# A change to a kernel

A Trainium2 kernel in raw Bass. Each change is traced through the code before it is run; then its result is given, and at the end why.

## The inputs

From the reference program:

~~~python
D_MODEL = 1024
BATCH = 1
SEQ = 1024
DEPTH = 1
MLA_HEADS = 8
Q_LORA_RANK = 256
KV_LORA_RANK = 128
QK_NOPE_DIM = 64
QK_ROPE_DIM = 32
V_HEAD_DIM = 64
ROPE_THETA = 10000.0
Q_BLOCK = 128
SSM_GROUP = 16
SSM_GROUPS = 32
SSM_WIDTH = SSM_GROUP * SSM_GROUPS
SSM_STATE = 64
DT_MIN = 0.001
DT_MAX = 0.1
D_FF = 2816
FFN_RES = 0.5
EPS = 1e-6
N_BRANCH = 2
MAX_POS_OFFSET = 4096
OFF_CQ = 0
OFF_CKV = OFF_CQ + Q_LORA_RANK
OFF_KR = OFF_CKV + KV_LORA_RANK
OFF_U = OFF_KR + QK_ROPE_DIM
OFF_GA = OFF_U + SSM_WIDTH
OFF_GS = OFF_GA + D_MODEL
IN_PROJ = OFF_GS + D_MODEL
kernel_name = "hybrid_mla_s5_macaron_encoder"
~~~

The reference program's inputs, by name, type and shape:

~~~text
x: float32 [1, 1024, 1024]
positions: int32 [1, 1024]
ffn1_norm: float32 [1, 1024]
ffn1_w_gate: float32 [1, 1024, 2816]
ffn1_w_up: float32 [1, 1024, 2816]
ffn1_w_down: float32 [1, 2816, 1024]
mix_norm: float32 [1, 1024]
w_in: float32 [1, 1024, 2976]
q_norm: float32 [1, 256]
w_uq: float32 [1, 256, 768]
kv_norm: float32 [1, 128]
w_ukv: float32 [1, 128, 1024]
w_o_attn: float32 [1, 512, 1024]
ssm_lambda_re: float32 [1, 2, 32, 64]
ssm_lambda_im: float32 [1, 2, 32, 64]
ssm_log_dt: float32 [1, 2, 32]
ssm_b_re: float32 [1, 2, 32, 64, 16]
ssm_b_im: float32 [1, 2, 32, 64, 16]
ssm_c_re: float32 [1, 2, 32, 16, 64]
ssm_c_im: float32 [1, 2, 32, 16, 64]
ssm_d: float32 [1, 512]
w_glu: float32 [1, 512, 1024]
b_glu: float32 [1, 1024]
w_o_ssm: float32 [1, 512, 1024]
w_out: float32 [1, 1024, 1024]
ffn2_norm: float32 [1, 1024]
ffn2_w_gate: float32 [1, 1024, 2816]
ffn2_w_up: float32 [1, 1024, 2816]
ffn2_w_down: float32 [1, 2816, 1024]
final_norm: float32 [1024]
~~~

## The kernel

This version passes the check below. Parts that the changes do not touch are left out, as marked.

~~~python
import math
from contextlib import ExitStack
import numpy as np
import concourse.bass as bass
from concourse import mybir
F32 = mybir.dt.float32
F32R = mybir.dt.float32r
I32 = mybir.dt.int32
ALU = mybir.AluOpType
ACT = mybir.ActivationFunctionType
AX = mybir.AxisListType
def two_pi_parts():
    rest, parts = 2 * math.pi, []
    for _ in range(3):
# ... lines 15 to 18 left out
P = 128
SEQ = 1024
D = 1024
F = 2816
ST = SEQ // P
KT = D // P
# ... lines 25 to 29 left out
def three_passes(pe, out, lhs_hi, lhs_lo, rhs_hi, rhs_lo, first, last):
    pe.matmul(out, lhs_hi, rhs_hi, start=first, stop=False)
    pe.matmul(out, lhs_hi, rhs_lo, start=False, stop=False)
    return pe.matmul(out, lhs_lo, rhs_hi, start=False, stop=last)
class Phase(ExitStack):
    def __init__(self, nc):
        super().__init__()
        self.taken = []
        def clear():
            if self.taken:
                nc.clear_and_free_semaphores(self.taken)
                nc.all_engine_barrier()
        self.callback(clear)
def semaphores(nc, ctx, tag):
    def sem(name):
        ctx.taken.append(nc.alloc_semaphore(f"{tag}_{name}"))
        return ctx.taken[-1]
    return sem
class Chain:
    def __init__(self, eng, s, n=0):
        self.eng, self.s, self.n = eng, s, n
# ... lines 51 to 61 left out
def reduce_angle(link, ang, turns, tmp, quarter):
    dve = link.eng
    link(dve.tensor_scalar(turns, ang, 1.0 / (2 * math.pi), quarter, ALU.mult, ALU.add))
    link(dve.tensor_scalar(turns, turns, ROUND, None, ALU.add))
    link(dve.tensor_scalar(turns, turns, ROUND, None, ALU.subtract))
    for part in TWO_PI_PARTS:
        link(dve.scalar_tensor_tensor(out=ang, in0=turns, scalar=-part, in1=ang, op0=ALU.mult, op1=ALU.add))
    if quarter:
# ... lines 70 to 110 stand in the diff
            pe.wait_ge(self.read[n % 2], n // 2)
# ... lines 112 to 118 stand in the diff
    def __init__(self, nc, ctx, tag, jobs, lhs, psum):
        sb = lambda n, s, d=F32: ctx.enter_context(nc.sbuf_tensor(f"{tag}_{n}", s, d))
        sem = semaphores(nc, ctx, tag)
        self.jobs, self.lhs, self.psum = jobs, lhs, psum
        self.raw = [sb(f"raw{i}", [P, HALF]) for i in range(2)]
        self.hi = sb("hi", [P, 2, HALF], F32R)
        self.lo = sb("lo", [P, 2, HALF], F32R)
        self.raw_in = [sem(f"raw_in{i}") for i in range(2)]
        self.hi_done, self.lo_done, self.k_done, self.mm_done, self.read = (sem(n) for n in ("hi_done", "lo_done", "k_done", "mm_done", "read"))
    def units(self):
        return [(j, k) for j in range(len(self.jobs)) for k in range(self.jobs[j][0].shape[0] // P)]
    def load(self, sp, n):
        units = self.units()
        w, parts, width = self.jobs[units[n][0]]
        k = units[n][1]
        if n >= 2:
            sp.wait_ge(self.lo_done, n - 1)
        for at, cols in parts:
            sp.dma_start(self.raw[n % 2][:, at:at + cols.stop - cols.start], w[k * P:(k + 1) * P, cols]).then_inc(self.raw_in[n % 2], 16)
# ... lines 138 to 140 left out
    def high(self, act, n):
        units = self.units()
        if n >= len(units):
            return
        width = self.jobs[units[n][0]][2]
        act.wait_ge(self.raw_in[n % 2], self.arrived(n))
        if n >= 2:
            act.wait_ge(self.k_done, n - 1)
        act.copy(self.hi[:, n % 2, 0:width], self.raw[n % 2][:, 0:width]).then_inc(self.hi_done, 1)
    def low(self, eng, n):
        units = self.units()
        if n >= len(units):
            return
        width = self.jobs[units[n][0]][2]
        eng.wait_ge(self.hi_done, n + 1)
        if n >= 2:
            eng.wait_ge(self.k_done, n - 1)
        eng.tensor_tensor(self.lo[:, n % 2, 0:width], self.raw[n % 2][:, 0:width], self.hi[:, n % 2, 0:width].bitcast(F32), ALU.subtract).then_inc(self.lo_done, 1)
    def products(self, pe, only=None):
        units = self.units()
        for n, (j, k) in enumerate(units):
# ... lines 162 to 164 left out
            last = k == w.shape[0] // P - 1
            pe.wait_ge(self.lo_done, n + 1)
            for m in range(ST):
                if k == 0 and j:
                    pe.wait_ge(self.read, (j - 1) * ST + m + 1)
                hi, lo = self.lhs(j, k, m)
                mm = three_passes(pe, self.psum[:, m, 0:width], hi, lo, self.hi[:, n % 2, 0:width], self.lo[:, n % 2, 0:width], k == 0, last)
                if m == ST - 1:
                    mm.then_inc(self.k_done, 1)
                elif last:
                    mm.then_inc(self.mm_done, 1)
    def wait_bank(self, eng, j, m):
        if m < ST - 1:
            eng.wait_ge(self.mm_done, j * (ST - 1) + m + 1)
        else:
            eng.wait_ge(self.k_done, sum(1 for u in self.units() if u[0] <= j))
class Norm:
    def __init__(self, nc, ctx, tag, gain, rows, ident, nT_hi, nT_lo, psum):
        sb = lambda n, s, d=F32: ctx.enter_context(nc.sbuf_tensor(f"{tag}_{n}", s, d))
        sem = semaphores(nc, ctx, tag)
        self.gain, self.rows, self.ident = gain, rows, ident
        self.hi, self.lo, self.psum = nT_hi, nT_lo, psum
        self.gb = sb("gb", [P, D])
        self.xn = sb("xn", [P, 2, D])
        self.stat = sb("stat", [P, 5, ST])
        self.s_gain, self.s_sq, self.s_var, self.s_sqrt, self.s_rstd = map(sem, ("gain", "sq", "var", "sqrt", "rstd"))
        self.s_xn, self.s_tr, self.s_hi, self.s_lo = map(sem, ("xn", "tr", "nhi", "nlo"))
    def load(self, sp):
        sp.dma_start(self.gb[:], self.gain.rearrange("(a d) -> a d", a=1).broadcast_to([P, D])).then_inc(self.s_gain, 16)
# ... lines 194 to 215 left out
    def dve_low(self, dve, m):
        sl = slice(m * P, (m + 1) * P)
        dve.wait_ge(self.s_hi, m + 1)
        ps = self.psum[:, 2 * (m % 4):2 * (m % 4) + 2, :].rearrange("p a (k s) -> p (a k) s", s=P)
        dve.tensor_tensor(self.lo[:, :, sl], ps, self.hi[:, :, sl].bitcast(F32), ALU.subtract).then_inc(self.s_lo, 1)
# ... lines 221 to 227 left out
    def act_high(self, act):
        for m in range(ST):
            act.wait_ge(self.s_tr, m + 1)
            ps = self.psum[:, 2 * (m % 4):2 * (m % 4) + 2, :].rearrange("p a (k s) -> p (a k) s", s=P)
            act.copy(self.hi[:, :, m * P:(m + 1) * P], ps).then_inc(self.s_hi, 1)
# ... lines 233 to 242 left out
def ffn_phase(nc, tag, gain, w_gate, w_up, w_down, rows, ident, psum, x=None, finish=None):
    NP = F // (2 * P)
    with Phase(nc) as ctx:
        sb = lambda n, s, d=F32: ctx.enter_context(nc.sbuf_tensor(f"{tag}_{n}", s, d))
        sem = semaphores(nc, ctx, tag)
# ... lines 248 to 250 left out
        raw = [sb(f"raw{i}", [P, D]) for i in range(3)]
# ... lines 252 to 259 left out
        raw_in = [sem(f"raw_in{i}") for i in range(3)]
# ... lines 261 to 266 left out
        ps = lambda slot, half: psum[:, 2 * slot + half, :]
# ... lines 268 to 275 left out
        def _(sp):
# ... lines 277 to 280 left out
            def unit(n, slot, src, third):
                if not isinstance(n, int) or n >= 3:
                    sp.wait_ge(w_lo_done, n - 2)
                sp.dma_start(raw[slot][:] if len(src.shape) == 2 else raw[slot][:].rearrange("p (k f) -> p k f", k=KT), src).then_inc(raw_in[slot], 16)
# ... lines 285 to 292 left out
            slot0 = 0
            for t in range(2):
                gu(0, t, 0)
            slot0, slotd = 4 % 3, (4 + 4) % 3
# ... lines 297 to 302 left out
        def split_high(act, slot, n3, dst):
            act.wait_ge(raw_in[slot], n3 * 16)
            act.copy(dst, raw[slot][:]).then_inc(w_hi_done, 1)
        def split_low(dve, slot, n, dst, hi):
            dve.wait_ge(w_hi_done, n + 1)
            dve.tensor_tensor(dst, raw[slot][:], hi.bitcast(F32), ALU.subtract).then_inc(w_lo_done, 1)
        @block.scalar
        def _(act):
# ... lines 311 to 316 left out
            def pair(p, par, first=False, last=False):
                for t in range(2):
# ... lines 319 to 335 left out
                    act.copy(hT_hi[:, par, t, :], h[:, t, :]).then_inc(h_hi_done, 1)
# ... lines 337 to 348 left out
        def _(dve):
# ... lines 350 to 358 left out
            def pair(p, par, first=False, last=False):
                base = p * 6 + 4
                for t in range(2):
                    def low(j):
                        if not last:
                            dve.wait_ge(gu_done, p * 4 + 2 * t + 1 + j)
                            u = 2 * t + j
                            split_low(dve, (u + 4) % 3, base + u, w_lo[:, t, j, :], w_hi[:, t, j, :])
                    low(0)
# ... lines 368 to 370 left out
                    low(1)
                    dve.wait_ge(h_hi_done, p * 2 + t + 1)
                    dve.tensor_tensor(hT_lo[:, par, t, :], h[:, t, :], hT_hi[:, par, t, :].bitcast(F32), ALU.subtract).then_inc(h_lo_done, 1)
# ... lines 374 to 388 left out
        def _(pe):
            norm.pe(pe)
            pe.wait_ge(norm.s_lo, ST)
            def gate_up(p):
                for t in range(2):
                    for j in range(2):
# ... lines 395 to 401 left out
                        for half in range(2):
                            for k in range(KT):
                                mm = three_passes(pe, ps(2 * t + j, half), w_hi[:, t, j, k * P:(k + 1) * P], w_lo[:, t, j, k * P:(k + 1) * P],
                                                  nT_hi[:, k, half * HALF:(half + 1) * HALF], nT_lo[:, k, half * HALF:(half + 1) * HALF],
                                                  k == 0, k == KT - 1)
                        mm.then_inc(gu_done, 1)
            def down(q, par, last=False):
                pe.wait_ge(h_lo_done, q * 2 + 2)
                pe.wait_ge(w_lo_done, q * 6 + 10 if not last else 4 + 6 * (NP - 1) + 2)
                for m in range(ST):
# ... lines 412 to 417 left out
                    for half in range(2):
                        for t in range(2):
                            mm = three_passes(pe, ps(m % 4, half), hT_hi[:, par, t, m * P:(m + 1) * P], hT_lo[:, par, t, m * P:(m + 1) * P],
                                              d_hi[:, t, half * HALF:(half + 1) * HALF], d_lo[:, t, half * HALF:(half + 1) * HALF],
                                              t == 0, t == 1)
                    mm.then_inc(down_tile, 1)
# ... lines 424 to 442 left out
GROUPS, STATE, SG = 32, 64, 16
T = P // SG
CH = SEQ // T
WIDTH = GROUPS * SG
SLOTS = 2 * T - 1
QR, KVR, NOPE, ROPE, VH, HEADS = 256, 128, 64, 32, 64, 8
OFF_CKV = QR
OFF_KR = OFF_CKV + KVR
OFF_U = OFF_KR + ROPE
# ... lines 452 to 458 stand in the diff
    sb = lambda n, s, d=F32: ctx.enter_context(nc.sbuf_tensor(f"{tag}_{n}", s, d))
    return sb, semaphores(nc, ctx, tag)
def project_phase(nc, w, rows, ident, psum, nT_hi, nT_lo, u, kept, latent_rows):
    with Phase(nc) as ctx:
        sb, sem = tools(nc, ctx, "pj")
        zrow = sb("zrow", [P, ST, ZW])
        norm = Norm(nc, ctx, "pjn", w["mix_norm"][0], rows, ident, nT_hi, nT_lo, psum)
        w_in = w["w_in"][0]
        half = ROPE // 2
        latent = [(0, slice(0, OFF_U)), (OFF_U, slice(OFF_KR + half, OFF_U)), (OFF_U + half, slice(OFF_KR, OFF_KR + half))]
# ... lines 469 to 476 left out
        def _(sp):
            norm.load(sp)
            rp.load(sp, 0)
            rp.load(sp, 1)
            sp.dma_start(kept.rearrange("(m p) d -> p m d", p=P), rows[:]).then_inc(s_kept, 16)
            for n in range(2, NU):
                rp.load(sp, n)
# ... lines 484 to 488 left out
        def _(act):
            norm.act_squares(act, lambda e, m: None)
            norm.act_high(act)
            for j in range(2):
                for k in range(KT):
                    rp.high(act, j * KT + k)
                    if j == 1 and k == 1:
                        for m in range(ST):
                            rp.wait_bank(act, 0, m)
                            act.copy(zrow[:, m, :], psum[:, m, 0:ZW]).then_inc(rp.read, 1)
            for m in range(ST):
                rp.wait_bank(act, 1, m)
                act.copy(u[:, :, m, :], psum[:, m, :].rearrange("p (g i) -> p g i", i=SG)).then_inc(rp.read, 1)
        @block.vector
        def _(dve):
            norm.dve(dve)
            for n in range(NU):
                rp.low(dve, n)
# ... lines 507 to 511 left out
class Gates:
    def __init__(self, nc, ctx, tag, w_in, first, end, nT_hi, nT_lo, psum, gates, sig, room=None):
        sem = semaphores(nc, ctx, tag)
        self.gp = ColumnProduct(nc, ctx, tag, w_in, [OFF_GA + n * P for n in range(first, end)], nT_hi, nT_lo, psum, room=room)
        self.first, self.N, self.gates, self.sig = first, end - first, gates, sig
        self.out = [sem("out0"), sem("out1")]
    def sync(self, sp):
        gp = self.gp
        for n in range(self.N):
            if n + 2 < self.N:
                gp.load(sp, n + 2)
# ... lines 523 to 525 left out
        for i in range(2):
            sp.wait_ge(self.out[i], 16 * len(range(i, self.N, 2)))
    def sigmoid(self, act, n):
        gp = self.gp
        act.wait_ge(gp.mm_done, n + 1)
        if n >= 2:
            act.wait_ge(self.out[n % 2], 16 * (n // 2))
        act.activation(self.sig[:, n % 2, :].rearrange("p (a b) -> p a b", a=2), gp.ps[n % 2], ACT.Sigmoid).then_inc(gp.read[n % 2], 1)
        gp.high(act, n + 2)
def ssm_setup_phase(nc, w, ident, psum, nT_hi, nT_lo, gates, E_mat, C_mat, lam8, Bb, C0, tmp):
    with Phase(nc) as ctx:
        sb, sem = tools(nc, ctx, "sa")
# ... lines 538 to 546 left out
        X = [e.rearrange("p g (t i) -> p g t i", i=SG) for e in E_mat]
        side = Gates(nc, ctx, "g1", w["w_in"][0], 0, GATES_BESIDE_SETUP, nT_hi, nT_lo, psum, gates, sig)
# ... lines 549 to 553 left out
        def _(sp):
            side.gp.load(sp, 0)
            for c, a in enumerate((w["ssm_lambda_re"], w["ssm_lambda_im"])):
                sp.dma_start(lam_raw[:, c, :].rearrange("g (d p) -> g d p", d=2), a[0].rearrange("d g p -> g d p")).then_inc(s["lam"], 16)
            for d in range(2):
                h = slice(64 * d, 64 * d + 64)
                sp.dma_start(ldt[h, :], w["ssm_log_dt"][0, d:d + 1, :].broadcast_to([64, GROUPS])).then_inc(s_ldt, 16)
                for c, a in enumerate((w["ssm_b_re"], w["ssm_b_im"])):
# ... lines 562 to 567 left out
        def _(pe):
            pe.wait_ge(s["lam"], 32)
            for c in range(2):
                mm = pe.transpose(psum[:, 4, c * GROUPS:(c + 1) * GROUPS], lam_raw[:, c, :], ident[0:GROUPS, 0:GROUPS])
            mm.then_inc(s["tr"], 1)
            pe.wait_ge(s["c"], 64)
            for c in range(2):
                for b in range(4):
                    mm = pe.transpose(psum[:, 5 + c, b * P:(b + 1) * P], c_raw[:, c, b, :], ident[:])
                mm.then_inc(s["tr"], 1)
            def turn(c):
# ... lines 579 to 581 left out
                for q in range(8 * c, 8 * c + 8):
                    if q >= 4:
                        pe.wait_ge(s["xe"], q - 3)
                    for g in range(4):
                        mm = pe.transpose(psum[:, 4 + q % 4, g * P:(g + 1) * P], X[c][:, q % 8 * 4 + g, :, :].rearrange("p t i -> p (t i)"), ident[:])
                    mm.then_inc(s["xt"], 1)
# ... lines 588 to 592 left out
        def _(act):
            side.gp.high(act, 0)
            act.wait_ge(s["tr"], 1)
            act.copy(lam[:], psum[:, 4, 0:2 * GROUPS].rearrange("p (c g) -> p c g", c=2)).then_inc(s["mag"], 1)
# ... lines 597 to 602 left out
            act.copy(C0[:, 0].rearrange("p g i -> p (g i)"), psum[:, 5, :]).then_inc(s_negc, 1)
# ... lines 604 to 606 left out
            for n in range(side.N):
                side.sigmoid(act, n)
                if n in TURN_AFTER:
                    c = TURN_AFTER.index(n)
                    for q in range(8 * c, 8 * c + 8):
                        g0 = q % 8 * 4
                        act.wait_ge(s["xt"], q + 1)
                        act.copy(E_mat[c][:, g0:g0 + 4, :], psum[:, 4 + q % 4, :].rearrange("p (g s) -> p g s", g=4)).then_inc(s["xe"], 1)
# ... lines 615 to 702 left out
def ssm_phase(nc, w, rows, rows_at, ident, psum, nT_hi, nT_lo, u, gates, C_mat):
    with ExitStack() as ctx:
        sb = lambda n, s: ctx.enter_context(nc.sbuf_tensor(f"ss_{n}", s, F32))
# ... lines 706 to 712 left out
        UT = common[:].rearrange("p (g c) -> p g c", g=GROUPS)
        with ExitStack() as inner:
            M = inner.enter_context(nc.sbuf_tensor("ss_M", [P, GROUPS, P], F32))
# ... lines 716 to 726 left out
def chunk_matrices(nc, ctx, psum, M, C_mat, Bb, C0, rest):
    sb, sem = tools(nc, ctx, "sc")
# ... lines 729 to 732 left out
    with nc.Block() as block:
        @block.tensor
        def _(pe):
            cm = lambda c, g, t0, t1: C_mat[c][:, g, t0:t1, :].rearrange("p t i -> p (t i)")
            pe.wait_ge(s_bz, 2)
            for g in range(GROUPS):
# ... lines 739 to 742 left out
                for a, b, lhs, rhs in ((0, T - 1, lambda c: Bz[:, 1, c, g, :], lambda c: cm(c, g, 1, T)),
                                       (T - 1, T, lambda c: Bb[:, c, g, :], lambda c: C0[:, c, g, :]),
                                       (T, SLOTS, lambda c: Bz[:, 0, c, g, :], lambda c: cm(c, g, 0, T - 1))):
                    for c in range(2):
                        mm = pe.matmul(out[:, a * SG:b * SG], lhs(c), rhs(c), start=c == 0, stop=c == 1)
                if g % 2:
                    mm.then_inc(s_mm, 1)
        @block.scalar
        def _(act):
            for q in range(GROUPS // 2):
                act.wait_ge(s_mm, q + 1)
                act.copy(kern[:, 2 * q:2 * q + 2, :], psum[0:SG, q % 8, :].rearrange("p (g x) -> p g x", g=2)[:, :, 0:SLOTS * SG]).then_inc(s_cp, 1)
# ... lines 755 to 769 left out
def within_chunks(nc, ctx, w, ident, psum, u, M, UT):
    sb, sem = tools(nc, ctx, "sw")
# ... lines 772 to 774 left out
    with nc.Block() as block:
# ... lines 776 to 779 left out
        def _(pe):
            def inside(q):
# ... lines 782 to 784 left out
                for g in range(4 * q, 4 * q + 4):
                    mm = pe.matmul(psum[:, q % 4, g % 4 * P:(g % 4 + 1) * P], UT[:, g, :], M[:, g, :], start=True, stop=True)
                mm.then_inc(s_y, 1)
            for q in range(NQ):
                if q >= 4:
                    pe.wait_ge(s_utc, q - 3)
                for g in range(4):
                    mm = pe.transpose(psum[:, 4 + q % 4, g * P:(g + 1) * P], u[:, 4 * q + g, :, :].rearrange("p t i -> p (t i)"), ident[:])
                mm.then_inc(s_ut, 1)
# ... lines 794 to 797 left out
        def _(act):
            for q in range(NQ):
                act.wait_ge(s_ut, q + 1)
                act.copy(UT[:, 4 * q:4 * q + 4, :], psum[:, 4 + q % 4, :].rearrange("p (g c) -> p g c", g=4)).then_inc(s_utc, 1)
# ... lines 802 to 811 left out
def scan_chunks(nc, ctx, w, rows, rows_at, psum, nT_hi, nT_lo, gates, E_mat, UT, lam8, H):
    sb, sem = tools(nc, ctx, "sd")
    prod = sb("prod", [P, 2, 2, GROUPS])
    s_e, s_ec, s_mul, s_sum, s_scan = map(sem, ("e", "e_cp", "mul", "sum", "scan"))
    side = Gates(nc, ctx, "g2", w["w_in"][0], GATES_BESIDE_SETUP, 2 * D // P, nT_hi, nT_lo, psum, gates, rows[:, 4:6, :], rows_at)
    NQ = 2 * GROUPS // 4
    with nc.Block() as block:
        @block.sync
        def _(sp):
            side.gp.load(sp, 0)
            side.gp.load(sp, 1)
            side.sync(sp)
        @block.tensor
        def _(pe):
            for q in range(NQ):
# ... lines 827 to 829 left out
                for g in range(4):
                    mm = pe.matmul(psum[:, 4 + q % 4, g * P:(g + 1) * P], E_mat[c][:, g0 + g, :], UT[:, g0 + g, :], start=True, stop=True)
                mm.then_inc(s_e, 1)
            for n in range(side.N):
                side.gp.product(pe, n)
        @block.scalar
        def _(act):
            for q in range(NQ):
                c, g0 = q // 8, q % 8 * 4
                act.wait_ge(s_e, q + 1)
                ps = psum[:, 4 + q % 4, :].rearrange("p (g c) -> p c g", g=4)
                act.copy(H[0:64, 1:CH + 1, c, g0:g0 + 4], ps[0:64]).then_inc(s_ec, 1)
                act.copy(H[64:128, CH:0:-1, c, g0:g0 + 4], ps[64:128]).then_inc(s_ec, 1)
            side.gp.high(act, 0)
            side.gp.high(act, 1)
            for n in range(side.N):
                side.sigmoid(act, n)
        @block.gpsimd
        def _(pool):
            for n in range(side.N):
                side.gp.low(pool, n)
# ... lines 851 to 862 left out
def chunk_outputs(nc, ctx, psum, u, y, H, Hn, C_mat):
    sb, sem = tools(nc, ctx, "se")
    s_fw, s_bw, s_y, s_sum = map(sem, ("forward", "backward", "y", "y_sum"))
    with nc.Block() as block:
        @block.tensor
        def _(pe):
            for q in range(GROUPS // 4):
                pe.wait_ge(s_fw, q // 2 * 2 + 2)
                pe.wait_ge(s_bw, q // 2 * 2 + 2)
                for g in range(4 * q, 4 * q + 4):
                    for c in range(2):
                        mm = pe.matmul(psum[:, q, g % 4 * P:(g % 4 + 1) * P], Hn[c][:, g, :], C_mat[c][:, g].rearrange("p t i -> p (t i)"), start=c == 0, stop=c == 1)
                mm.then_inc(s_y, 1)
# ... lines 876 to 890 left out
        def _(act):
            for b in range(GROUPS // 8):
                for c in range(2):
                    act.copy(Hn[c][0:64, 8 * b:8 * b + 8, :].rearrange("p g c -> p c g"), H[0:64, 0:CH, c, 8 * b:8 * b + 8]).then_inc(s_fw, 1)
            for b in range(GROUPS // 8):
                act.wait_ge(s_sum, 2 * b + 2)
                act.activation(u[:, 8 * b:8 * b + 8].rearrange("p g t i -> p (g t i)"), y[:, 8 * b:8 * b + 8, :].rearrange("p a b -> p (a b)"), ACT.Gelu_apprx_tanh)
def glu_phase(nc, w, rows, ident, psum, y, gates, partial, kept):
    with Phase(nc) as ctx:
        sb, sem = tools(nc, ctx, "gl")
        NB = WIDTH // P
        yT_hi, yT_lo = sb("yT_hi", [P, NB, SEQ], F32R), sb("yT_lo", [P, NB, SEQ], F32R)
        sT_hi, sT_lo = sb("sT_hi", [P, NB, SEQ], F32R), sb("sT_lo", [P, NB, SEQ], F32R)
        bias = sb("bias", [P, 2 * NB])
# ... lines 905 to 912 stand in the diff
        two = lambda ap: ap.rearrange("p (a b) -> p a b", a=2)
        NT = 2 * NB
        yb = y[:].rearrange("p g t i -> p (g t i)").rearrange("p (b t c) -> p b t c", b=NB, t=T)
        dest = lambda a, b, tq: a[:, b, :].rearrange("p (c t) -> p t c", t=T)[:, 4 * tq:4 * tq + 4, :]
        bank = lambda n: psum[:, 4 + n % 4, :].rearrange("p (t c) -> p t c", t=4)
        @block.sync
        def _(sp):
            sp.dma_start(bias[:], w["b_glu"][0].rearrange("(n p) -> p n", p=P), allow_slow_non_contiguous=True).then_inc(s_b, 16)
            for n in range(glu.N):
                glu.load(sp, n)
                if n == 3:
                    sp.dma_start(rows[:], kept.rearrange("(m p) d -> p m d", p=P)).then_inc(s_kept, 16)
            for n in range(2):
                wos.load(sp, n)
                sp.dma_start(gate[:, n, :], gates[D + n * P:D + (n + 1) * P, :]).then_inc(s_g[n], 16)
            for n in range(KT):
                if n + 2 < KT:
                    wos.load(sp, n + 2)
                sp.wait_ge(wos.read[n % 2], n // 2 + 1)
                if n + 2 < KT:
                    sp.dma_start(gate[:, n % 2, :], gates[D + (n + 2) * P:D + (n + 3) * P, :]).then_inc(s_g[n % 2], 16)
                sp.dma_start(partial[n * P:(n + 1) * P, :], out[:, n % 2, :]).then_inc(s_o[n % 2], 16)
            for i in range(2):
                sp.wait_ge(s_o[i], 16 * KT // 2)
            sp.wait_ge(s_kept, 16)
        @block.tensor
        def _(pe):
            for n in range(NT):
                b, tq = n // 2, n % 2
                if n >= 4:
                    pe.wait_ge(s_lo, n - 3)
                for t in range(4):
                    mm = pe.transpose(psum[:, 4 + n % 4, t * P:(t + 1) * P], yb[:, b, 4 * tq + t, :], ident[:])
                mm.then_inc(s_t, 1)
            pe.wait_ge(s_lo, NT)
            for n in range(glu.N):
                glu.product(pe, n)
            pe.wait_ge(s_vlo, NB)
            for n in range(KT):
                wos.product(pe, n)
        @block.scalar
# ... lines 954 to 959 stand in the diff
            act.wait_ge(s_b, 16)
            for b in range(NB):
                act.wait_ge(glu.mm_done, 2 * b + 1)
# ... lines 963 to 972 stand in the diff
                wos.high(act, n + 2)
        @block.vector
# ... lines 975 to 980 stand in the diff
            dve.wait_ge(s_b, 16)
            for b in range(NB):
                dve.wait_ge(glu.mm_done, 2 * b + 2)
                dve.wait_ge(glu.read[0], b + 1)
                if b >= 2:
# ... lines 986 to 995 stand in the diff
                dve.wait_ge(wos.mm_done, n + 1)
                dve.wait_ge(s_g[n % 2], 16 * (n // 2 + 1))
                if n >= 2:
                    dve.wait_ge(s_o[n % 2], 16 * (n // 2))
                dve.tensor_tensor(two(out[:, n % 2, :]), wos.ps[n % 2], two(gate[:, n % 2, :]), ALU.mult).then_inc(wos.read[n % 2], 1)
                wos.low(dve, n + 2)
def attention_phase(nc, w, ident, psum, latent_rows, aT_hi, aT_lo):
    with Phase(nc) as ctx:
        sb, sem = tools(nc, ctx, "at")
        NL = 3
        lT_hi, lT_lo = sb("lT_hi", [P, NL, SEQ], F32R), sb("lT_lo", [P, NL, SEQ], F32R)
        krT = sb("krT", [P, SEQ])
        trig = sb("trig", [P, SEQ])
        with Phase(nc) as inner:
            latents(nc, inner, w, ident, psum, latent_rows, lT_hi, lT_lo, krT, trig)
        head_loop(nc, ctx, w, ident, psum, lT_hi, lT_lo, krT, trig, aT_hi, aT_lo)
def latents(nc, ctx, w, ident, psum, latent_rows, lT_hi, lT_lo, krT, trig):
    sb, sem = tools(nc, ctx, "la")
# ... lines 1014 to 1020 left out
    s_gb, s_pos, s_cst, s_sq, s_var, s_sqrt, s_link, s_zn, s_tr, s_hi, s_lo, s_ang, s_kr, s_sgn = map(
        sem, ("gb", "pos", "cst", "sq", "var", "sqrt", "link", "zn", "tr", "hi", "lo", "ang", "kr", "sgn"))
    Rp = slice(64, 128)
    bank = lambda m: psum[:, m, 0:3 * P].rearrange("p (k s) -> p k s", k=3)
    with nc.Block() as block:
# ... lines 1026 to 1034 left out
        def _(act):
# ... lines 1036 to 1043 left out
            for m in range(ST):
                act.wait_ge(s_tr, m + 1)
                act.copy(krT[Rp, m * P:(m + 1) * P], psum[Rp, m, 3 * P:4 * P])
                act.copy(lT_hi[:, :, m * P:(m + 1) * P], bank(m)).then_inc(s_hi, 1)
        @block.vector
        def _(dve):
            link = Chain(dve, s_link)
            def low(m):
                sl = slice(m * P, (m + 1) * P)
                dve.wait_ge(s_hi, m + 1)
                dve.tensor_tensor(lT_lo[:, :, sl], bank(m), lT_hi[:, :, sl].bitcast(F32), ALU.subtract)
# ... lines 1055 to 1058 left out
            C, S = slice(64, 96), slice(96, 128)
            reduce_angle(link, ang[C], turns[C], None, 0.25)
            reduce_angle(link, ang[S], turns[S], None, 0.0)
            dve.sem_inc(s_ang, 1)
            dve.wait_ge(s_sq, 2 * ST)
            for j, n in enumerate((QR, KVR)):
# ... lines 1065 to 1069 left out
            def row(m):
                if m >= 2:
                    dve.wait_ge(s_tr, m - 1)
                for j, sl in enumerate((slice(0, QR), slice(QR, QR + KVR))):
                    dve.scalar_tensor_tensor(out=zn[:, m % 2, sl], in0=zrow[:, m, sl], scalar=stat[:, 3, j, m:m + 1], in1=gb[:, sl],
                                             op0=ALU.mult, op1=ALU.mult).then_inc(s_zn, 1)
            for m in range(ST):
                row(m)
                if m:
                    low(m - 1)
            low(ST - 1)
            dve.wait_ge(s_sgn, 1)
            dve.tensor_scalar(trig[S], trig[S], cst[S, 1:2], None, ALU.mult)
# ... lines 1083 to 1090 left out
def head_loop(nc, ctx, w, ident, psum, lT_hi, lT_lo, krT, trig, aT_hi, aT_lo):
    sb, sem = tools(nc, ctx, "hd")
    KD = NOPE + ROPE
    raw = sb("raw", [P, 3, P])
# ... lines 1095 to 1107 left out
    names = "kr_rot raw_in w_hi w_lo proj proj_act proj_dve rot q_sum q_hi q_lo kr kr_hi kr_lo scores mx nmx exp inv diag ones tr tr_hi tr_lo pv spread av av_hi av_lo".split()
# ... lines 1109 to 1111 left out
    C, S = slice(64, 96), slice(96, 128)
# ... lines 1113 to 1134 left out
    def _(sp):
        def load(n):
            if not isinstance(n, int) or n > 0:
                sp.wait_ge(s["w_lo"], n)
            nq = n * KD
            sp.dma_start(raw[:, 0:2, 0:KD], w_uq[:, :, bass.ds(nq, KD)]).then_inc(s["raw_in"], 16)
            sp.dma_start(raw[:, 0:2, KD:KD + half_r], w_uq[:, :, bass.ds(nq + NOPE + half_r, half_r)]).then_inc(s["raw_in"], 16)
            sp.dma_start(raw[:, 0:2, KD + half_r:P], w_uq[:, :, bass.ds(nq + NOPE, half_r)]).then_inc(s["raw_in"], 16)
            sp.dma_start(raw[:, 2, :], w_ukv[:, bass.ds(n * P, P)]).then_inc(s["raw_in"], 16)
# ... lines 1144 to 1146 left out
    def proj_mm(pe, n, x, par):
# ... lines 1148 to 1153 left out
        if x < 2:
            for k in range(2):
                mm = three_passes(pe, bank, w_hi[:, k, :], w_lo[:, k, :], lT_hi[:, k, hs(x)], lT_lo[:, k, hs(x)], k == 0, k == 1)
        elif x < 4:
            mm = three_passes(pe, bank[0:NOPE], w_hi[:, 2, 0:NOPE], w_lo[:, 2, 0:NOPE], lT_hi[:, 2, hs(x - 2)], lT_lo[:, 2, hs(x - 2)], True, True)
        else:
            for m in range(ST):
                sl = slice(m * P, (m + 1) * P)
                mm = three_passes(pe, bank[:, m * VH:(m + 1) * VH], lT_hi[:, 2, sl], lT_lo[:, 2, sl],
                                  w_hi[:, 2, NOPE:], w_lo[:, 2, NOPE:], True, True)
        mm.then_inc(s["proj"], 1)
    def scores(pe, h, qt, par):
# ... lines 1166 to 1171 left out
        for half in range(2):
            mm = three_passes(pe, psum[:, 2 * (qt % 2) + half, :], QT_hi[0:KD, par, qt * P:(qt + 1) * P], QT_lo[0:KD, par, qt * P:(qt + 1) * P],
                              KT_hi[0:KD, par, hs(half)], KT_lo[0:KD, par, hs(half)], True, True)
        mm.then_inc(s["scores"], 1)
# ... lines 1176 to 1183 left out
    def values(pe, jj, j, par):
# ... lines 1185 to 1190 left out
        for k in range(ST):
            mm = three_passes(pe, pv_out, V_hi[:, par, k, :], V_lo[:, par, k, :], PT_hi[:, j % 2, k, :], PT_lo[:, j % 2, k, :], k == 0, k == ST - 1)
        mm.then_inc(s["pv"], 1)
    @block.tensor
    def _(pe):
# ... lines 1196 to 1209 left out
        N = HEADS * ST
# ... lines 1211 to 1215 left out
    def _(act):
        def split(n):
            act.wait_ge(s["raw_in"], n * 64 + 64)
            if not isinstance(n, int) or n > 0:
                act.wait_ge(s["proj"], n * 5)
            act.copy(w_hi[:], raw[:]).then_inc(s["w_hi"], 1)
        def project(n, x, par):
            act.wait_ge(s["proj"], n * 5 + x + 1)
            if x < 2:
                if not (isinstance(n, int) and n == 0):
                    act.wait_ge(s["q_lo"], n * 2 + x - 1)
                act.copy(qf[0:NOPE, x, :], bank[0:NOPE]).then_inc(s["proj_act"], 1)
            elif x < 4:
                if not (isinstance(n, int) and n < 2):
                    act.wait_ge(s["scores"], n * 8 - 8)
                act.copy(KT_hi[0:NOPE, par, hs(x - 2)], bank[0:NOPE]).then_inc(s["proj_act"], 1)
            else:
                if not (isinstance(n, int) and n < 2):
                    act.wait_ge(s["pv"], n * 4 - 4)
                act.copy(V_hi[:, par], bank.rearrange("p (m v) -> p m v", m=ST)).then_inc(s["proj_act"], 1)
        def queries(n, x, par):
# ... lines 1237 to 1240 left out
            act.copy(QT_hi[0:KD, par, hs(x)], qf[0:KD, x, :]).then_inc(s["q_hi"], 1)
        def turned(g, qt, jj):
            if qt % 2 == 0 and not (isinstance(jj, int) and jj < 2):
                act.wait_ge(s["pv"], jj - 1)
            for b in range(2):
                act.wait_ge(s["tr"], g * 2 + b + 1)
                act.copy(pt(PT_hi, qt, b), tbank(b)).then_inc(s["tr_hi"], 1)
# ... lines 1248 to 1255 left out
        def spread_out(jj):
# ... lines 1257 to 1259 left out
            act.copy(spread[:], inv_out).then_inc(s["spread"], 1)
        def attended(jj, j, hpar, hq):
            rows = slice(hpar * VH, (hpar + 1) * VH)
            act.wait_ge(s["av"], jj + 1)
            act.copy(aT_hi[rows, bass.ds(hq, 1), j * 256:(j + 1) * 256].rearrange("p a q -> p (a q)"), att[rows, j % 2, :]).then_inc(s["av_hi"], 1)
        split(0)
        act.wait_ge(s["kr"], 1)
        for par in range(2):
            act.copy(KT_hi[C, par, :], krT[C, :]).then_inc(s["kr_hi"], 1)
# ... lines 1269 to 1291 left out
        N = HEADS * ST
# ... lines 1293 to 1299 left out
    def _(dve):
        def split(n):
            dve.wait_ge(s["w_hi"], n + 1)
            dve.tensor_tensor(w_lo[:], raw[:], w_hi[:].bitcast(F32), ALU.subtract).then_inc(s["w_lo"], 1)
        def project(n, x, par):
            dve.wait_ge(s["proj"], n * 5 + x + 1)
            if x < 2:
# ... lines 1307 to 1309 left out
                dve.tensor_tensor(rot[C, x, :], bank[S], trig[S, hs(x)], ALU.mult).then_inc(s["rot"], 1)
                dve.tensor_tensor(qf[C, x, :], bank[C], trig[C, hs(x)], ALU.mult).then_inc(s["proj_dve"], 1)
            else:
                dve.wait_ge(s["proj_act"], n * 5 + x + 1)
                if x < 4:
                    dve.tensor_tensor(KT_lo[0:NOPE, par, hs(x - 2)], bank[0:NOPE], KT_hi[0:NOPE, par, hs(x - 2)].bitcast(F32), ALU.subtract).then_inc(s["proj_dve"], 1)
                else:
                    dve.tensor_tensor(V_lo[:, par].rearrange("p m v -> p (m v)"), bank, V_hi[:, par].rearrange("p m v -> p (m v)").bitcast(F32), ALU.subtract).then_inc(s["proj_dve"], 1)
# ... lines 1318 to 1325 left out
        def turned(g, qt):
            for b in range(2):
                dve.wait_ge(s["tr_hi"], g * 2 + b + 1)
                dve.tensor_tensor(pt(PT_lo, qt, b), tbank(b), pt(PT_hi, qt, b).bitcast(F32), ALU.subtract).then_inc(s["tr_lo"], 1)
# ... lines 1330 to 1342 left out
        dve.tensor_tensor(prob[C, 0, :], krT[S], trig[S], ALU.mult).then_inc(s["kr_rot"], 1)
# ... lines 1344 to 1346 left out
        for par in range(2):
            dve.wait_ge(s["kr_hi"], par + 1)
            dve.tensor_tensor(KT_lo[C, par, :], krT[C, :], KT_hi[C, par, :].bitcast(F32), ALU.subtract).then_inc(s["kr_lo"], 1)
# ... lines 1350 to 1369 left out
        N = HEADS * ST
        inverse(N - 1, ST - 1)
        turned(N - 2, ST - 2)
        attended(N // 2 - 2, 2, 1, HEADS // 2 - 1)
        turned(N - 1, ST - 1)
        attended(N // 2 - 1, 3, 1, HEADS // 2 - 1)
    @block.gpsimd
    def _(pool):
        def queries(n, x, par):
# ... lines 1379 to 1388 left out
            pool.tensor_tensor(QT_lo[0:KD, par, hs(x)], qf[0:KD, x, :], QT_hi[0:KD, par, hs(x)].bitcast(F32), ALU.subtract).then_inc(s["q_lo"], 1)
# ... lines 1390 to 1394 left out
        def attended(jj, j, hpar, hq, g):
# ... lines 1396 to 1399 left out
            pool.tensor_tensor(dst(aT_lo), att[rows, j % 2, :], dst(aT_hi).bitcast(F32), ALU.subtract).then_inc(s["av_lo"], 1)
# ... lines 1401 to 1414 left out
        heads(head)(pool)
        N = HEADS * ST
        pool.wait_ge(s["av_lo"], N // 2 - 2)
        diagonal(N - 1, ST - 1, N // 2 - 1)
        attended(N // 2 - 2, 2, 1, HEADS // 2 - 1, N - 1)
        attended(N // 2 - 1, 3, 1, HEADS // 2 - 1, N - 1)
def merge_phase(nc, w, psum, rows, aT_hi, aT_lo, gates, partial):
    with Phase(nc) as ctx:
# ... lines 1423 to 1429 stand in the diff
        s_g, s_p = [sem("g0"), sem("g1")], [sem("p0"), sem("p1")]
        s_sum, s_hi, s_lo = sem("sum"), sem("hi"), sem("lo")
        NU = len(rp.units())
        two = lambda ap: ap.rearrange("p (a b) -> p a b", a=2)
        block = ctx.enter_context(nc.Block())
        def add(dve, j, m):
            rp.wait_bank(dve, j, m)
            sl = slice(j * HALF, (j + 1) * HALF)
            dve.tensor_tensor(rows[:, m, sl], psum[:, m, :], rows[:, m, sl], ALU.add).then_inc(rp.read, 1)
        @block.sync
        def _(sp):
            for n in range(KT):
                woa.load(sp, n)
                if n >= 2:
                    sp.wait_ge(s_sum, n - 1)
                sp.dma_start(gate[:, n % 2, :], gates[n * P:(n + 1) * P, :]).then_inc(s_g[n % 2], 16)
                sp.dma_start(part[:, n % 2, :], partial[n * P:(n + 1) * P, :]).then_inc(s_p[n % 2], 16)
            for n in range(NU):
                rp.load(sp, n)
        @block.scalar
# ... lines 1450 to 1457 stand in the diff
                rp.high(act, n)
        @block.vector
# ... lines 1460 to 1472 stand in the diff
                dve.wait_ge(s_hi, n + 1)
                dve.tensor_tensor(mT_lo[:, n, :], val[:, n % 2, :], mT_hi[:, n, :].bitcast(F32), ALU.subtract).then_inc(s_lo, 1)
            for j in range(2):
                for k in range(KT):
                    rp.low(dve, j * KT + k)
                    if j and k == 1:
                        for m in range(ST):
                            add(dve, 0, m)
# ... lines 1481 to 1483 left out
        def _(pe):
            for n in range(KT):
                woa.product(pe, n)
            pe.wait_ge(s_lo, KT)
# ... lines 1488 to 1490 left out
        sb, sem = tools(nc, ctx, "fi")
# ... lines 1492 to 1516 left out
def build(nc, w, out):
    gates = nc.dram_tensor("gates", [2 * D, SEQ], F32, kind="Internal").ap()
# ... lines 1519 to 1521 left out
    with ExitStack() as ctx:
        rows_at = -(-nc.sbuf_base // 32) * 32
        rows = ctx.enter_context(nc.sbuf_tensor("rows", [P, ST, D], F32))
        ident = ctx.enter_context(nc.sbuf_tensor("ident", [P, P], F32))
        psum = ctx.enter_context(nc.psum_tensor("psum", [P, 8, HALF], F32))
        make_ident(nc, ident, ctx.enter_context(nc.semaphore("ident_done")))
        ffn_phase(nc, "f1", w["ffn1_norm"][0], w["ffn1_w_gate"][0], w["ffn1_w_up"][0], w["ffn1_w_down"][0], rows, ident, psum, x=w["x"][0])
        with ExitStack() as outer:
            u = outer.enter_context(nc.sbuf_tensor("u", [P, GROUPS, T, SG], F32))
            with ExitStack() as inner:
                C_mat = [inner.enter_context(nc.sbuf_tensor(f"C_mat{c}", [P, GROUPS, T, SG], F32)) for c in range(2)]
                nT_hi, nT_lo = (inner.enter_context(nc.sbuf_tensor(n, [P, KT, SEQ], F32R)) for n in ("nT_hi", "nT_lo"))
# ... lines 1534 to 1536 left out
        with ExitStack() as outer:
            aT_hi, aT_lo = (outer.enter_context(nc.sbuf_tensor(n, [P, HEADS // 2, SEQ], F32R)) for n in ("aT_hi", "aT_lo"))
            attention_phase(nc, w, ident, psum, latent_rows, aT_hi, aT_lo)
            merge_phase(nc, w, psum, rows, aT_hi, aT_lo, gates, partial)
        ffn_phase(nc, "f2", w["ffn2_norm"][0], w["ffn2_w_gate"][0], w["ffn2_w_up"][0], w["ffn2_w_down"][0], rows, ident, psum)
        final_phase(nc, w, psum, rows, out)
INPUTS = ["x", "positions", "ffn1_norm", "ffn1_w_gate", "ffn1_w_up", "ffn1_w_down", "mix_norm", "w_in", "q_norm", "w_uq", "kv_norm",
          "w_ukv", "w_o_attn", "ssm_lambda_re", "ssm_lambda_im", "ssm_log_dt", "ssm_b_re", "ssm_b_im", "ssm_c_re", "ssm_c_im",
          "ssm_d", "w_glu", "b_glu", "w_o_ssm", "w_out", "ffn2_norm", "ffn2_w_gate", "ffn2_w_up", "ffn2_w_down", "final_norm"]
def rope_const():
    half = ROPE // 2
    freq = (np.float32(10000.0) ** (-np.arange(0, ROPE, 2, dtype=np.float32) / np.float32(ROPE))).astype(np.float32)
    sign = np.ones(P, np.float32)
    sign[P - ROPE:P - half] = -1.0
    return np.stack([np.tile(freq, P // half), sign], axis=1)
def kernel(**inputs):
# ... lines 1553 to 1557 left out
    w = {name: nc.dram_tensor(name, a.shape, mybir.dt.from_np(a.dtype), kind="ExternalInput").ap() for name, a in arrays.items()}
# ... lines 1559 to 1562 left out
~~~

## The check

Each version is built for the chip and then run in the instruction-level simulator with its race detector on. The run must end, and the outputs must be finite and agree with the reference within bounds. A version can fail by a data race, a semaphore race, a deadlock, NaN or inf, wrong values, a read of memory that it has not written, or a refusal by the build. The simulator fills memory that was never written with NaN and refuses most reads of bytes that still belong to an earlier tile.

## Change 1, to the kernel above

~~~diff
--- before.py
+++ after.py
@@ -70,41 +70,43 @@
         link(dve.tensor_scalar(ang, ang, math.pi / 2, None, ALU.add))
     link(dve.tensor_scalar(ang, ang, PI_DOWN, -PI_DOWN, ALU.min, ALU.max))
 class ColumnProduct:
-    def __init__(self, nc, ctx, tag, w, tiles, rhs_hi, rhs_lo, psum, slot0=0, room=None):
+    def __init__(self, nc, ctx, tag, w, tiles, rhs_hi, rhs_lo, psum, slot0=0, room=None, S=2):
         sb = lambda n, s, d=F32: ctx.enter_context(nc.sbuf_tensor(f"{tag}_{n}", s, d))
         sem = semaphores(nc, ctx, tag)
-        self.K = w.shape[0] // P
+        self.K, self.S = w.shape[0] // P, S
         self.w, self.tiles, self.N = w.rearrange("(k p) f -> p k f", p=P), tiles, len(tiles)
         self.rhs_hi, self.rhs_lo = rhs_hi, rhs_lo
-        self.raw = [sb(f"raw{i}", [P, self.K, P]) for i in range(2)]
+        self.raw = [sb(f"raw{i}", [P, self.K, P]) for i in range(S)]
         if room is None:
-            self.hi = sb("hi", [P, 2, self.K, P], F32R)
-            self.lo = sb("lo", [P, 2, self.K, P], F32R)
+            self.hi = sb("hi", [P, S, self.K, P], F32R)
+            self.lo = sb("lo", [P, S, self.K, P], F32R)
         else:
-            size = 2 * self.K * P * 4
-            self.hi, self.lo = (nc.alloc_sbuf_tensor_at(f"{tag}_{n}", [P, 2, self.K, P], F32R, offset=room + i * size) for i, n in enumerate(("hi", "lo")))
+            size = S * self.K * P * 4
+            self.hi, self.lo = (nc.alloc_sbuf_tensor_at(f"{tag}_{n}", [P, S, self.K, P], F32R, offset=room + i * size) for i, n in enumerate(("hi", "lo")))
         self.ps = [psum[:, slot0 + 2 * i:slot0 + 2 * i + 2, :] for i in range(2)]
-        self.raw_in = [sem(f"raw_in{i}") for i in range(2)]
+        self.raw_in = [sem(f"raw_in{i}") for i in range(S)]
         self.hi_done, self.lo_done, self.mm_done = sem("hi_done"), sem("lo_done"), sem("mm_done")
         self.read = [sem(f"read{i}") for i in range(2)]
     def load(self, sp, n):
-        if n >= 2:
-            sp.wait_ge(self.lo_done, n - 1)
-        sp.dma_start(self.raw[n % 2][:], self.w[:, :, self.tiles[n]:self.tiles[n] + P]).then_inc(self.raw_in[n % 2], 16)
+        if n >= self.N:
+            return
+        if n >= self.S:
+            sp.wait_ge(self.lo_done, n - self.S + 1)
+        sp.dma_start(self.raw[n % self.S][:], self.w[:, :, self.tiles[n]:self.tiles[n] + P]).then_inc(self.raw_in[n % self.S], 16)
     def high(self, act, n):
         if n >= self.N:
             return
-        act.wait_ge(self.raw_in[n % 2], 16 * (n // 2 + 1))
-        if n >= 2:
-            act.wait_ge(self.mm_done, n - 1)
-        act.copy(self.hi[:, n % 2], self.raw[n % 2][:]).then_inc(self.hi_done, 1)
+        act.wait_ge(self.raw_in[n % self.S], 16 * (n // self.S + 1))
+        if n >= self.S:
+            act.wait_ge(self.mm_done, n - self.S + 1)
+        act.copy(self.hi[:, n % self.S], self.raw[n % self.S][:]).then_inc(self.hi_done, 1)
     def low(self, dve, n):
         if n >= self.N:
             return
         dve.wait_ge(self.hi_done, n + 1)
-        if n >= 2:
-            dve.wait_ge(self.mm_done, n - 1)
-        dve.tensor_tensor(self.lo[:, n % 2], self.raw[n % 2][:], self.hi[:, n % 2].bitcast(F32), ALU.subtract).then_inc(self.lo_done, 1)
+        if n >= self.S:
+            dve.wait_ge(self.mm_done, n - self.S + 1)
+        dve.tensor_tensor(self.lo[:, n % self.S], self.raw[n % self.S][:], self.hi[:, n % self.S].bitcast(F32), ALU.subtract).then_inc(self.lo_done, 1)
     def product(self, pe, n):
         pe.wait_ge(self.lo_done, n + 1)
         if n >= 2:
@@ -112,7 +114,7 @@
         for half in range(2):
             sl = slice(half * HALF, (half + 1) * HALF)
             for k in range(self.K):
-                mm = three_passes(pe, self.ps[n % 2][:, half, :], self.hi[:, n % 2, k, :], self.lo[:, n % 2, k, :],
+                mm = three_passes(pe, self.ps[n % 2][:, half, :], self.hi[:, n % self.S, k, :], self.lo[:, n % self.S, k, :],
                                   self.rhs_hi[:, k, sl], self.rhs_lo[:, k, sl], k == 0, k == self.K - 1)
         mm.then_inc(self.mm_done, 1)
 class RowProduct:
@@ -452,7 +454,7 @@
 OFF_GA = OFF_U + WIDTH
 OFF_GS = OFF_GA + D
 ZW = OFF_KR + 2 * ROPE
-GATES_BESIDE_SETUP = 7
+GATES_BESIDE_SETUP = 6
 TURN_AFTER = (3, 4)
 SCALE = (NOPE + ROPE) ** -0.5
 def tools(nc, ctx, tag):
@@ -905,8 +907,8 @@
         sig, val = sb("sig", [P, SEQ]), sb("val", [P, 2, SEQ])
         gate, out = sb("gate", [P, 2, SEQ]), sb("out", [P, 2, SEQ])
         order = [c for b in range(NB) for c in (WIDTH + b * P, b * P)]
-        glu = ColumnProduct(nc, ctx, "glu", w["w_glu"][0], order, yT_hi, yT_lo, psum)
-        wos = ColumnProduct(nc, ctx, "wos", w["w_o_ssm"][0], [n * P for n in range(KT)], sT_hi, sT_lo, psum, 4)
+        glu = ColumnProduct(nc, ctx, "glu", w["w_glu"][0], order, yT_hi, yT_lo, psum, S=3)
+        wos = ColumnProduct(nc, ctx, "wos", w["w_o_ssm"][0], [n * P for n in range(KT)], sT_hi, sT_lo, psum, 4, S=3)
         s_b, s_t, s_hi, s_lo, s_sig, s_vhi, s_vlo = map(sem, ("b", "t", "yhi", "ylo", "sig", "vhi", "vlo"))
         s_g, s_o, s_kept = [sem("g0"), sem("g1")], [sem("o0"), sem("o1")], sem("kept")
         block = ctx.enter_context(nc.Block())
@@ -954,6 +956,7 @@
         def _(act):
             glu.high(act, 0)
             glu.high(act, 1)
+            glu.high(act, 2)
             for n in range(NT):
                 act.wait_ge(s_t, n + 1)
                 act.copy(dest(yT_hi, n // 2, n % 2), bank(n)).then_inc(s_hi, 1)
@@ -963,10 +966,10 @@
                 if b:
                     act.wait_ge(glu.read[1], b)
                 act.activation(two(sig[:]), glu.ps[0], ACT.Sigmoid, bias=bias[:, NB + b:NB + b + 1]).then_inc(glu.read[0], 1)
-                glu.high(act, 2 * b + 2)
+                glu.high(act, 2 * b + 3)
                 act.wait_ge(glu.read[1], b + 1)
                 act.copy(sT_hi[:, b, :], val[:, b % 2, :]).then_inc(s_vhi, 1)
-                glu.high(act, 2 * b + 3)
+                glu.high(act, 2 * b + 4)
             wos.high(act, 0)
             wos.high(act, 1)
             for n in range(KT):
@@ -975,6 +978,7 @@
         def _(dve):
             glu.low(dve, 0)
             glu.low(dve, 1)
+            glu.low(dve, 2)
             for n in range(NT):
                 dve.wait_ge(s_hi, n + 1)
                 dve.tensor_tensor(dest(yT_lo, n // 2, n % 2), bank(n), dest(yT_hi, n // 2, n % 2).bitcast(F32), ALU.subtract).then_inc(s_lo, 1)
@@ -986,10 +990,10 @@
                     dve.wait_ge(s_vlo, b - 1)
                 dve.scalar_tensor_tensor(out=two(val[:, b % 2, :]), in0=glu.ps[1], scalar=bias[:, b:b + 1], in1=two(sig[:]),
                                          op0=ALU.add, op1=ALU.mult).then_inc(glu.read[1], 1)
-                glu.low(dve, 2 * b + 2)
+                glu.low(dve, 2 * b + 3)
                 dve.wait_ge(s_vhi, b + 1)
                 dve.tensor_tensor(sT_lo[:, b, :], val[:, b % 2, :], sT_hi[:, b, :].bitcast(F32), ALU.subtract).then_inc(s_vlo, 1)
-                glu.low(dve, 2 * b + 3)
+                glu.low(dve, 2 * b + 4)
             wos.low(dve, 0)
             wos.low(dve, 1)
             for n in range(KT):
@@ -1423,7 +1427,7 @@
         sb, sem = tools(nc, ctx, "mg")
         mT_hi, mT_lo = sb("mT_hi", [P, KT, SEQ], F32R), sb("mT_lo", [P, KT, SEQ], F32R)
         gate, part, val = sb("gate", [P, 2, SEQ]), sb("part", [P, 2, SEQ]), sb("val", [P, 2, SEQ])
-        woa = ColumnProduct(nc, ctx, "woa", w["w_o_attn"][0], [n * P for n in range(KT)], aT_hi, aT_lo, psum)
+        woa = ColumnProduct(nc, ctx, "woa", w["w_o_attn"][0], [n * P for n in range(KT)], aT_hi, aT_lo, psum, S=3)
         lhs = lambda j, k, m: (mT_hi[:, k, m * P:(m + 1) * P], mT_lo[:, k, m * P:(m + 1) * P])
         w_out = w["w_out"][0]
         rp = RowProduct(nc, ctx, "wo", [(w_out, [(0, slice(j * HALF, (j + 1) * HALF))], HALF) for j in range(2)], lhs, psum)
@@ -1450,8 +1454,9 @@
         def _(act):
             woa.high(act, 0)
             woa.high(act, 1)
+            woa.high(act, 2)
             for n in range(KT):
-                woa.high(act, n + 2)
+                woa.high(act, n + 3)
                 act.wait_ge(s_sum, n + 1)
                 act.copy(mT_hi[:, n, :], val[:, n % 2, :]).then_inc(s_hi, 1)
             for n in range(NU):
@@ -1460,13 +1465,14 @@
         def _(dve):
             woa.low(dve, 0)
             woa.low(dve, 1)
+            woa.low(dve, 2)
             for n in range(KT):
                 dve.wait_ge(woa.mm_done, n + 1)
                 dve.wait_ge(s_g[n % 2], 16 * (n // 2 + 1))
                 if n >= 2:
                     dve.wait_ge(s_lo, n - 1)
                 dve.tensor_tensor(two(val[:, n % 2, :]), woa.ps[n % 2], two(gate[:, n % 2, :]), ALU.mult).then_inc(woa.read[n % 2], 1)
-                woa.low(dve, n + 2)
+                woa.low(dve, n + 3)
                 dve.wait_ge(woa.read[n % 2], n // 2 + 1)
                 dve.wait_ge(s_p[n % 2], 16 * (n // 2 + 1))
                 dve.tensor_tensor(val[:, n % 2, :], val[:, n % 2, :], part[:, n % 2, :], ALU.add).then_inc(s_sum, 1)
~~~

### Trace

1. The hunks in order.
 - `ColumnProduct`: new `S=2` sets the slot count of `raw`, `hi`, `lo` and `raw_in`. Waits become `n - S + 1`, and `load` returns for `n >= N`. The PSUM slots `ps` and `read` stay at two.
 - `product`: indexes `hi`/`lo` by `n % S`.
 - `GATES_BESIDE_SETUP` goes from 7 to 6, so g1 has 6 tiles and g2 has 10.
 - `glu`, `wos`: S=3. `glu.high/low(2)` is added up front, and the loop calls move to `2b+3` and `2b+4`. The `wos` calls stay `0, 1, n+2`.
 - `woa`: S=3. `high/low(2)` is added up front, and the loop calls move to `n+3`.

2. Class arithmetic with S=3. Does `load(3)` overwrite `raw[0]` too early? It waits `lo_done >= 1`. `low(0)` follows `hi_done >= 1`, so both readers are finished. `high(3)` waits `raw_in[0] >= 16*(3//3+1) = 32` and `mm_done >= 1`, which is the end of product 0, the last reader of `hi[:, 0]`. `low(3)` waits `hi_done >= 4` and `mm_done >= 1`. For n=7: slot 1, `raw_in[1] >= 48`, `lo_done >= 5`, `mm_done >= 5`. Loads 1, 4 and 7 give 48. `load(7)` is issued only after `lo_done` 5, which includes `low(4)`, so `high(4)`'s wait on `raw_in[1]` has already been met. No two DMAs on one semaphore overlap.

3. Defaulted S=2: every expression reduces to the old one (`n - 1`, `n % 2`). `size = 2*8*128*4 = 8192` bytes, so g2's `hi` and `lo` take 16 KiB from `rows_at`. That is `rows[:, 0:4]`, and `sig` takes `rows[:, 4:6]`. They are disjoint.

4. `GATES_BESIDE_SETUP = 6`. g1 runs n=0..5, and `TURN_AFTER = (3, 4)` lies inside. `turn(c)` covers q=0..15, and `act` handles the same q after n=3 and n=4. The final waits use `16 * len(range(i, N, 2))` = 48 for each parity. g2 starts at tile 6 with N=10, and both drain waits are 80. The PE caller of `turn` and the engine running g1's `low` are left out. The printed loops all use `side.N`.

5. Does `glu` cover all units? NB=4, N=8, K=4. Up front 0, 1, 2; b=0 gives 3, 4; b=1 gives 5, 6; b=2 gives 7 and 8 (returns); b=3 returns twice. Each unit is split once, on both engines.

6. Does `glu` stall? At b=0 `act` waits `mm_done >= 1` (product 0 needs `lo_done >= 1`), then does the sigmoid. `high(3)` needs `load(3)`, and `sp` issues that after `lo_done >= 1` with no other wait before it. DVE waits `mm_done >= 2`, consumes, and runs `low(3)` on `hi_done >= 4`. `act` passes `read[1] >= 1`, copies, and runs `high(4)` on `mm_done >= 2`. `low(4)` then follows. b=1 needs products 2 and 3, which are units already split. At b=3 products 6 and 7 need lows 6 and 7, issued at b=1 and b=2. It runs through.

7. `wos` with S=3 but calls at `n + 2`. `sp` loads 0 and 1, then 2 at n=0 with no wait, since slot 2 is fresh. Load 3 at n=1 follows `read[0] >= 1` and waits `lo_done >= 1`. `high(2)` waits `raw_in[2] >= 16`; `low(2)` comes after tile 0's multiply; product 2 waits `lo_done >= 3`. Load n+2 is issued before `sp`'s `read[n % 2]` wait, so nothing loops back. At n=5 unit 7 is loaded, and n=6 and 7 load nothing.

8. Space. The glu phase holds rows 32, ident 0.5, u 16, yT 32, sT 32, sig/val/gate/out 28, glu 18, wos 18 KiB: about 177 KiB. Merge holds 32 + 0.5 + aT 32 + mT 64 + 24 + woa 18 + the row product's 12, about 183 KiB. The Trainium skill's SBUF page gives about 208 KiB usable, so both fit with room.

9. `woa` in `merge_phase`, the sync queue by hand. n=0: `load(0)`, gate, part. n=1: `load(1)`, gate, part. n=2: `woa.load(sp, 2)`, then `sp.wait_ge(s_sum, n - 1)`, i.e. `s_sum >= 1`, then gate and part. n=3: `load(3)`. So `load(3)` stands behind `s_sum >= 1`.

10. Scalar queue: `high(0)`, `high(1)`, `high(2)` complete, since loads 0..2 need no `s_sum`. Then n=0: `woa.high(act, 3)` waits `raw_in[0] >= 32`. `load(0)` gave 16, and only `load(3)` brings the next 16.

11. Vector queue: `low(0..2)` complete and `lo_done` = 3. At n=0 `mm_done >= 1` is met by product 0, `s_g[0] >= 16` is met, and the multiply raises `woa.read[0]`. Then `woa.low(dve, 3)` waits `hi_done >= 4`. The add with `.then_inc(s_sum, 1)` for tile 0 stands after it on the same queue.

12. Can anything break the circle? `s_sum` is raised only by that add. It sits behind `low(3)`, which needs `high(3)`, which needs `load(3)`, which sits behind `s_sum >= 1`. The early return does not apply, because 3 < N = 8. The PE does products 0 and 1. Product 2 needs only `read[0] >= 1` and `lo_done >= 3`, so `mm_done` reaches 3. None of these raises `hi_done`, `raw_in[0]` or `s_sum`.

13. Before the change the call at n=0 was `low(2)`, fed by `load(2)`, which is printed ahead of the `s_sum` wait in iteration 2. The shift by one unit moved the need past that wait.

14. Weighing. Steps 2 to 8 leave the earlier phases ordered and the build within space. The remaining doubt there is g1's unprinted callers. The circle of steps 9 to 12 has no dependence on timing and is met at the first tile of the merge phase. The forecast is a hang in which SP, Activation and Vector wait on each other.

Verdict before the run: it deadlocks (chance of passing: 2 in 100).

### Result

The version deadlocked.

~~~text
DeadlockException: Deadlock detected!
simulate(): machine quiescent with 5 timeline(s) still parked — deadlock:
  Core 0: SP waits for DVE, DVE waits for ACT, ACT waits for SP.
  The program has branches, so an instruction said to be still to come may never run.
  Core 0: SP is stuck at I-11867 (DMACopy, kernel.py:1449): mg_sum (Sem120) is 0 and must be >= 1. DVE I-12025 (TensorTensor, kernel.py:1478) would add 1, but comes 3 instructions after I-12021, where DVE is stuck; 7 more instructions would add to it.
  Core 0: DVE is stuck at I-12021 (EventSemaphore, just before kernel.py:109): woa_hi_done (Sem104) is 3 and must be >= 4. ACT I-11934 (TensorCopy, kernel.py:102) would add 1, but comes 1 instruction after I-11933, where ACT is stuck; 4 more instructions would add to it.
  Core 0: ACT is stuck at I-11933 (EventSemaphore, just before kernel.py:102): woa_raw_in0 (Sem101) is 16 and must be >= 32. SP I-11870 (DMACopy, kernel.py:95) would add 16, but comes 2 instructions after I-11867, where SP is stuck; 1 more instruction would add to it.
  Core 0: PL is stuck at I-12810 (EventSemaphore, just before kernel.py:40): barrier_Pool_Activation_PE_DVE_SP_gather (Sem96) is 0 and must be >= 4. SP I-12807 (Drain, just after kernel.py:139) would add 1, but comes 34 instructions after I-11867, where SP is stuck; 23 more instructions would add to it.
  ... the rest is left out
~~~

## Trying a fix

Steps 9 to 12 found it: `mg_sum` at 0 of 1 is the wait ahead of `load(3)`, `woa_hi_done` at 3 of 4 is `low(3)`, `woa_raw_in0` at 16 of 32 is `high(3)`. A repair must issue `load(n + 1)` before iteration n's `s_sum` wait.

~~~diff
--- before.py
+++ after.py
@@ -1443,6 +1443,7 @@
         @block.sync
         def _(sp):
+            woa.load(sp, 0)
             for n in range(KT):
-                woa.load(sp, n)
+                woa.load(sp, n + 1)
                 if n >= 2:
                     sp.wait_ge(s_sum, n - 1)
~~~

`high(n + 3)` and `low(n + 3)` precede sum n; `load(n + 3)` now precedes the matching `s_sum >= n + 1` wait. `load(n + 1)` itself waits only for `lo_done >= n - 1`, which comes from unit n - 2, split long before. `load(8)` returns, so each slot's count is unchanged and no space is added. A fault hidden in the merge tail or the second feed-forward phase is the remaining risk, a small one, since `glu` ran with three slots. Chance of passing: 94 in 100.

The patched version passed the check.

The run confirms that the patched version ends, passes the race detector and agrees with the reference; it was not run on a chip. The patch cures the fault: SP issues `load(3)` before its first `s_sum` wait, and all three `woa` slots stay. It adds one order: the gate and part transfers of tile n are now issued after `load(n + 1)`. The "must" before the run was too strict: with SP left as it was, placing `woa.low(dve, n + 3)` after the add that raises `s_sum` would also break the circle (not run). `wos` still splits at `n + 2`, which is no fault: its third slot lets `high(n + 2)` come one product earlier, but `low(n + 2)` still stands behind tile n's multiply.

## Why change 1 failed

The deciding rule comes from the code: each engine's stream blocks at its `wait_ge`, so a wait cannot be met by anything whose own need stands later on the waiting queue.

Before the change the same SP order was safe. The splits at n=0 needed only `load(2)`, which is printed ahead of the first `s_sum` wait.

The Trainium skill's page on debugging hangs lists unsatisfiable semaphore waits as a kernel-level cause, so a chip would hang too (not run).

The trace in hindsight. The forecast of a hang was right, and steps 9 to 12 decided it. Step 12's "`mm_done` reaches 3" follows from the code; the printed part of the message does not show it.

Step 4 left g1's callers of `turn` and `low` open because those lines are left out. The failing run reached the merge phase, so they did not stop it earlier, and the patched version passed with that split unchanged. The space sums of step 8 recount to 176.5 and 182.5 KiB, and the build accepted both phases.

To carry over. When a change deepens a prefetch by shifting consumer calls to a later unit, here from `n + 2` to `n + 3`, check on the loading queue that the newly needed load still precedes any wait on a result that the consumer produces only after that call.
